# Two-layer transformer trunk with four sequence mixers and gated feed-forward blocks

A Trainium2 kernel in Tile, and a series of changes to it. Each change is traced through the code, then its result is given.

The kernel keeps 256 tokens of width 1024 in `xs` and runs two layers of norm, input projection, four mixers, output projection and gated feed-forward. The projection, feed-forward and some mixer products use operands split into a rounded high part and a remainder, and `product` issues three TensorE matmuls for each pair into PSUM. PSUM's eight banks are shared out as four `mm`, three `aux` and one `pv`. ScalarE and VectorE evacuate banks and compute the softmax, gate and split steps, GpSimd takes some SBUF elementwise work, and weights stream through the four-deep `wraw`, `whi` and `wlo` rings. The framework orders instructions by the tiles they read and write, and a ring slot passes on only when its earlier tile's last access is done.

## The inputs

The reference program's inputs, by name, type and shape:

~~~text
x: float32 [1, 256, 1024]
norm_mix: float32 [2, 1024]
w_in: float32 [2, 1024, 2964]
nsa_cmp_pos: float32 [2, 2, 32, 64]
nsa_cmp_w: float32 [2, 2, 2048, 64]
diff_lambda: float32 [2, 4, 32]
diff_norm: float32 [2, 64]
mlstm_conv_w: float32 [2, 4, 256]
mlstm_conv_b: float32 [2, 256]
mlstm_wq: float32 [2, 4, 64, 64]
mlstm_wk: float32 [2, 4, 64, 64]
mlstm_gate_b: float32 [2, 2, 4]
mlstm_norm: float32 [2, 256]
w_out: float32 [2, 1024, 1024]
norm_ffn: float32 [2, 1024]
w_gate: float32 [2, 1024, 2816]
w_up: float32 [2, 1024, 2816]
w_down: float32 [2, 2816, 1024]
norm_final: float32 [1024]
~~~

## The kernel

This version passes the check below. Parts that the changes do not touch are left out, as marked.

~~~python
import math
from contextlib import ExitStack
import numpy as np
import concourse.bass as bass
import concourse.tile as tile
from concourse import mybir
from concourse._compat import with_exitstack
F32 = mybir.dt.float32
F32R = mybir.dt.float32r
BF = mybir.dt.bfloat16
AF = mybir.ActivationFunctionType
OP = mybir.AluOpType
AX = mybir.AxisListType
PSUM = bass.MemoryType.PSUM
P = 128
SEQ = 256
D = 1024
NH = 4
HD = 64
KB = D // P
D_IN = 2964
D_FF = 2816
NFB = D_FF // P
DEPTH = 2
EPS = 1e-6
WARM = 11
NPOS = (1, 1, 0)
QB = 7
NS = 6
PB = 4
NCMP = 15
NEG = -1e30
_SRC = dict(aq=(0, 256), kc=(256, 64), vc=(320, 64), ks=(384, 64), vs=(448, 64), kw=(512, 64), vw=(576, 64),
            ag=(640, 12), bq=(652, 256), bk=(908, 256), bv=(1164, 256), cu=(1420, 256), cv=(1676, 256),
            ci=(1932, 4), cf=(1936, 4), co=(1940, 256), dq=(2196, 256), dk=(2452, 256), dv=(2708, 256))
_ORDER = ['aq', 'ks', 'kw', 'kc', 'vc', 'vs', 'vw', 'ag', 'ci', 'cf', 'cu', 'cv', 'co',
          'bq', 'bk', 'dq', 'dk', 'bv', 'dv']
COL = {}
_c = 0
for _n in _ORDER:
    COL[_n] = _c
    _c += _SRC[_n][1]
CHUNKS = [(c, min(512, D_IN - c)) for c in range(0, D_IN, 512)]
FSEG = [(0, 256)] + [(256 + 512 * i, 512) for i in range(5)]
GORD = [0, 2, 1, 3]
_KC = dict(cos64=128, sin64=128, cadd=30, c01=30, bdk=2, bd60=4, selk=30, selv=120, cos32=64, sin32=64, mdiag=128,
           moff=128)
KOFF = {}
# ... lines 49 to 52 left out
KCOLS = _c
KEARLY = KOFF['cos32']
_KB = dict(ident=128, causal=256, mdil=256, causalT=128)
BOFF = {}
# ... lines 57 to 60 left out
BCOLS = _c
@with_exitstack
def trunk(ctx, tc, x, xt, w_in, w_out, w_gu, w_dn, gains, gfin, cmpw, chan, rowp, ident_d, kf, kb, out):
    nc = tc.nc
    V, S, G, T = nc.vector, nc.scalar, nc.gpsimd, nc.tensor
    const = ctx.enter_context(tc.tile_pool(name="const", bufs=1))
    par = ctx.enter_context(tc.tile_pool(name="par", bufs=1))
    wp = ctx.enter_context(tc.tile_pool(name="wp", bufs=2))
    work = ctx.enter_context(tc.tile_pool(name="work", bufs=1))
    sm = ctx.enter_context(tc.tile_pool(name="sm", bufs=2))
    ps = ctx.enter_context(tc.tile_pool(name="ps", bufs=1, space=PSUM))
    def mmbank(name):
        return ps.tile([P, 512], F32, name=name, tag="mm", bufs=4)
    def aux(name):
        return ps.tile([P, 512], F32, name=name, tag="aux", bufs=3)
    def pvbank(name):
        return ps.tile([P, 512], F32, name=name, tag="pv", bufs=1)
    xs = const.tile([P, 2, D], F32, name="xs")
    ident = const.tile([P, P], F32, name="ident")
    kft = const.tile([P, KCOLS], F32, name="kft")
    kbt = const.tile([P, BCOLS], BF, name="kbt")
    gain = const.tile([P, DEPTH, 2, KB], F32, name="gain")
    S.dma_start(gain, gains)
    def kc(n, rows=P):
        return kft[0:rows, KOFF[n]:KOFF[n] + _KC[n]]
    def kbc(n):
        return kbt[:, BOFF[n]:BOFF[n] + _KB[n]]
    bigp = ctx.enter_context(tc.tile_pool(name="bigp", bufs=1))
    cur = {}
    slot = [0]
    def t4():
        i = 2 * D_IN + slot[0] % NS * 1024
        slot[0] += 1
        return cur['big'][:, i:i + 1024]
    def q512(name, dt=F32):
        return work.tile([P, 2, SEQ], dt, name=name, tag="q512", bufs=QB)
    def w512(name):
        return work.tile([P, 512], F32, name=name, tag="w512", bufs=4)
    def w256(name):
        return work.tile([P, NH, HD], F32, name=name, tag="w256", bufs=4)
    def halves(name):
        return [work.tile([P, 2, SEQ], F32R, name=name + str(i), tag="oT", bufs=8) for i in range(2)]
    wz = work.tile([P, D], BF, name="sq", bufs=1)[:, 0:512]
    V.memset(wz, 0.0)
    wb = aux("warm")
    for _ in range(WARM):
        T.matmul(wb, wz[:, 0:P], wz, start=True, stop=True)
    tz = const.tile([P, 1], BF, name="tz")
    S.activation(tz, wz[:, 0:1], AF.Tanh)
    nhalf = const.tile([P, 8], F32, name="nhalf")
    V.memset(nhalf, -0.5)
    uT = const.tile([P, 2, 260], F32, name="uT")
    G.memset(uT[:, :, 0:3], 0.0)
    v1c = const.tile([P, 2, NH, HD + 1], F32, name="v1c")
    v1d = const.tile([P, 2, NH, HD + 1], F32, name="v1d")
    for v in (v1c, v1d):
        G.memset(v[:, :, :, HD:HD + 1], 1.0)
    def bcast(ap):
        return ap.partition_broadcast(P)
    pars = []
    def load_positions(l):
        d = {'ch': par.tile([P, 554], F32, name="chan")}
        nc.sync.dma_start(d['ch'][:, 0:32], chan[l, :, 0:32])
        d['posr'] = d['ch'][:, 0:32].rearrange("p (q m c) -> p q m c", q=8, m=2)
        return d
    def load_params(l, d):
# ... lines 127 to 130 left out
        rw = par.tile([P, 456], F32, name="rowp")
# ... lines 132 to 137 left out
        lp = par.tile([P, 2, 32], F32, name="lp")
        ls = par.tile([P, 2], F32, name="ls")
        V.tensor_tensor(out=lp, in0=d['lamv'][:, 0:4:2, :], in1=d['lamv'][:, 1:4:2, :], op=OP.mult)
        V.tensor_reduce(out=ls, in_=lp, op=OP.add, axis=AX.X)
        le = par.tile([P, 2], F32, name="le")
        S.activation(le, ls, AF.Exp)
        d['nlam'] = par.tile([P, 1], F32, name="nlam")
        V.scalar_tensor_tensor(out=d['nlam'], in0=le[:, 1:2], scalar=-lam_init, in1=le[:, 0:1],
                               op0=OP.add, op1=OP.subtract)
        d['subg'] = par.tile([P, HD], F32, name="subg")
        V.tensor_scalar(d['subg'], d['dnorm'], 1.0 - lam_init, None, op0=OP.mult)
        d['hgh'] = par.tile([P, 256], F32, name="hgh")
        V.tensor_scalar(d['hgh'], d['mnorm'], 0.5, None, op0=OP.mult)
    def weight_unit(src, gn=None, parts=1):
        n = src.shape[-1]
        raw = wp.tile([P, 1024], F32, name="wraw", bufs=4)
        hi = wp.tile([P, 1024], F32R, name="whi", bufs=4)
        lo = wp.tile([P, 1024], F32R, name="wlo", bufs=4)
        for i in range(parts):
            c = slice(i * n // parts, (i + 1) * n // parts)
            nc.sync.dma_start(raw[:, c], src[:, c])
        if gn is None:
            S.activation(hi[:, :n], raw[:, :n], AF.Copy)
            V.tensor_tensor(out=lo[:, :n], in0=raw[:, :n], in1=hi[:, :n].bitcast(F32), op=OP.subtract)
            return hi, lo
        w = n // gn.shape[1]
        for k in range(gn.shape[1]):
            c = slice(k * w, (k + 1) * w)
            S.activation(hi[:, c], raw[:, c], AF.Copy, scale=gn[:, k:k + 1])
            V.scalar_tensor_tensor(out=lo[:, c], in0=raw[:, c], scalar=gn[:, k:k + 1], in1=hi[:, c].bitcast(F32),
                                   op0=OP.mult, op1=OP.subtract)
        return hi, lo
    def product(acc, xh, xl, wh, wl, first, last):
        T.matmul(acc, xh, wh, start=first, stop=False)
        T.matmul(acc, xh, wl, start=False, stop=False)
        T.matmul(acc, xl, wh, start=False, stop=last)
    def rstd_of(ms, shape, name):
        e = sm.tile([P] + shape, F32, name=name + "e")
        r = sm.tile([P] + shape, F32, name=name)
        n = 1
        for s in shape:
            n *= s
        G.tensor_scalar(e, ms, EPS, None, op0=OP.add)
        nh = nhalf[:, :n]
        if len(shape) == 2:
            nh = nh.rearrange("p (a b) -> p a b", a=shape[0])
        G.tensor_tensor(out=r, in0=e, in1=nh, op=OP.pow)
        return r
    def norm_tiles():
        hs = [work.tile([P, 4, SEQ], F32R, name="hT", bufs=2) for _ in range(2)]
        ls = [work.tile([P, 4, SEQ], F32R, name="lT", bufs=2) for _ in range(2)]
        return hs, ls, [(hs[k // 4][:, k % 4], ls[k // 4][:, k % 4]) for k in range(KB)]
    def norm_rstd(t, tag):
        sq = work.tile([P, D], BF, name="sq", bufs=1)
        ms = sm.tile([P, 1], F32, name="ms" + tag)
        S.activation(sq, xs[:, t, :], AF.Square, scale=1.0 / 32.0, accum_out=ms)
        return rstd_of(ms, [1], f"rstd{tag}{t}")
    def norm_in(tag):
        hs, ls, xT = norm_tiles()
        rs = []
        def part(t):
            tt = slice(t * P, (t + 1) * P)
            for h in range(2):
                pt = aux("xT")
                for j in range(4):
                    T.transpose(pt[:, j * P:(j + 1) * P], xs[:, t, (4 * h + j) * P:(4 * h + j + 1) * P], ident)
                p4 = heads(pt, 4)
                last = S.activation(hs[h][:, :, tt], p4, AF.Copy)
                V.tensor_tensor(out=ls[h][:, :, tt], in0=p4, in1=hs[h][:, :, tt].bitcast(F32), op=OP.subtract)
            if t:
                with tc.issue_after(last.ins):
                    rs.extend(norm_rstd(t, tag) for t in range(2))
        return xT, rs, part
    def rope(eng, zsrc, n, hd, t, dst, twice=()):
        c = kc('cos64' if hd == 32 else 'cos32').rearrange("p (t d) -> p t d", t=2)[:, t, :]
        s = kc('sin64' if hd == 32 else 'sin32').rearrange("p (t d) -> p t d", t=2)[:, t, :]
        w = 2 * hd
        t2 = w512("rope2")[:, :n * w].rearrange("p (n w) -> p n w", n=n)
        eng.tensor_tensor(out=dst, in0=zsrc, in1=c[:, None, :].to_broadcast([P, n, w]), op=OP.mult)
        eng.tensor_tensor(out=t2[:, :, 0:hd], in0=zsrc[:, :, hd:w],
                          in1=s[:, None, 0:hd].to_broadcast([P, n, hd]), op=OP.mult)
        eng.tensor_tensor(out=t2[:, :, hd:w], in0=zsrc[:, :, 0:hd],
                          in1=s[:, None, hd:w].to_broadcast([P, n, hd]), op=OP.mult)
        if not twice:
            eng.tensor_tensor(out=dst, in0=dst, in1=t2, op=OP.add)
        for a, b, out in twice:
            bc = [P, b - a, 2, w]
            eng.tensor_tensor(out=out.rearrange("p (n c w) -> p n c w", c=2, w=w),
                              in0=dst[:, a:b, None, :].to_broadcast(bc), in1=t2[:, a:b, None, :].to_broadcast(bc),
                              op=OP.add)
    def heads(ap, n):
        return ap.rearrange("p (n w) -> p n w", n=n)
    def split(shape, src, name, tag="split"):
        n = int(np.prod(shape[1:]))
        w, bufs = (288, 2) if tag == "split" else (256, 4)
        hi, lo = (work.tile([P, w], F32R, name=name, tag=tag, bufs=bufs)[0:shape[0], 0:n] for _ in range(2))
        if len(shape) == 3:
            hi, lo = (heads(a, shape[1]) for a in (hi, lo))
        S.activation(hi, src, AF.Copy)
        V.tensor_tensor(out=lo, in0=src, in1=hi.bitcast(F32), op=OP.subtract)
        return hi, lo
    def mixer_a(l, z, d):
        def zc(n, t, w):
            return z[:, t, COL[n]:COL[n] + w]
        pc = aux("cT")
        for t in range(2):
            T.transpose(pc[:, t * P:(t + 1) * P], zc('kc', t, P), ident)
        ext = w512("ext")[:, 0:288].rearrange("p (q m n) -> p q m n", q=8, m=2)
        V.tensor_copy(ext[:, :, :, 16:18], d['posr'])
        pv5 = pc[:, 0:256].rearrange("p (a q r) -> p q a r", a=16, q=8, r=2)
        for m in range(2):
            for half in range(2):
                dst, src = ext[64 * half:64 * half + 64, :, m, 0:16], pv5[64 * m:64 * m + 64, :, :, half]
                if half == m:
                    S.activation(dst, src, AF.Copy)
                else:
                    V.tensor_copy(dst, src)
        eh, el = split([P, 8, 36], ext.rearrange("p q m n -> p q (m n)"), "exts")
        py = aux("yT")
        for u in range(2):
            wh, wl = cur['cmpw'][u]
            for i in range(4):
                p, cs = 4 * u + i, slice(i * 256, (i + 1) * 256)
                product(py[0:36, 0:256], eh[:, p], el[:, p], wh[:, cs], wl[:, cs], p == 0, p == 7)
        yk = w512("yk")[0:36, 0:256].rearrange("p (a b d) -> p a b d", a=2, b=2)
        yv = work.tile([36, 2, HD], F32, name="yv")
        S.activation(yk, heads(py[0:36, 0:128], 2)[:, :, None, :].to_broadcast([36, 2, 2, HD]), AF.Copy)
        V.tensor_copy(yv, heads(py[0:36, 128:256], 2))
        pk = aux("kcs")
        selk, selv = heads(kc('selk', 36), 2), heads(kc('selv', 36), 2)
        for c in range(2):
            T.matmul(pk[:, 0:NCMP], yk[:, c].rearrange("p a d -> p (a d)"), selk[:, c], start=(c == 0), stop=(c == 1))
        for c in range(2):
            T.matmul(pk[0:60, 256:320], selv[:, c], yv[:, c], start=(c == 0), stop=(c == 1))
        kcb = work.tile([P, 2, NCMP], F32, name="kcb")
        V.tensor_tensor(out=kcb, in0=pk[:, None, 0:NCMP].to_broadcast([P, 2, NCMP]),
                        in1=kc('bdk')[:, :, None].to_broadcast([P, 2, NCMP]), op=OP.mult)
        vcb = heads(w512("vcb")[0:60, 0:256], NH)
        V.tensor_tensor(out=vcb, in0=pk[0:60, None, 256:320].to_broadcast([60, NH, HD]),
                        in1=kc('bd60', 60)[:, :, None].to_broadcast([60, NH, HD]), op=OP.mult)
        vcs = split([60, NH * HD], vcb.rearrange("p h d -> p (h d)"), "vcs", "w256")
        pq = aux("qT0")
        for t in range(2):
            for b in range(2):
                T.transpose(pq[:, b * SEQ + t * P:b * SEQ + (t + 1) * P], zc('aq', t, 256)[:, b * P:(b + 1) * P], ident)
        q0 = q512("q0")
        S.activation(q0, heads(pq, 2), AF.Copy, scale=0.125)
        pcs = aux("cs")
        for t in range(2):
            for b in range(2):
                T.matmul(pcs[:, (t * 2 + b) * 30:(t * 2 + b + 1) * 30], q0[:, b, t * P:(t + 1) * P],
                         kcb.rearrange("p a n -> p (a n)"), start=True, stop=True)
        gs = work.tile([P, 2, 12], F32, name="gs")
        S.activation(gs, z[:, :, COL['ag']:COL['ag'] + 12], AF.Tanh, scale=0.5)
        V.tensor_scalar(gs, gs, 0.5, 0.5, op0=OP.mult, op1=OP.add)
        def m4(n):
            return kc(n).rearrange("p (t n) -> p t n", t=2)
        cs = work.tile([P, 2, NH, NCMP], F32, name="cs")
        nm = sm.tile([P, 2, NH], F32, name="cnm")
# ... lines 297 to 306 left out
        zz = sm.tile([P, 2, NH], F32, name="czz")
# ... lines 308 to 324 left out
        for t in range(2):
# ... lines 326 to 332 left out
            for m in range(2):
                T.transpose(pkk[:, (2 * t + m) * P:(2 * t + m + 1) * P], kd[:, m * P:(m + 1) * P], ident)
        qs = [q512("qTa", F32R) for _ in range(2)]
        kh = q512("kTa", F32R).rearrange("p s (m k) -> p s m k", m=2)
        kl = q512("kTa", F32R)[0:64].rearrange("p s (m k) -> p s m k", m=2)
        for i in range(2):
            p3 = heads(pr[i], 2)
            S.activation(qs[i], p3, AF.Copy, scale=0.125)
            V.scalar_tensor_tensor(out=qs[i][64:P], in0=p3[64:P], scalar=0.125, in1=qs[i][64:P].bitcast(F32),
                                   op0=OP.mult, op1=OP.subtract)
        k4 = pkk.rearrange("p (s m k) -> p s m k", s=2, m=2)
        S.activation(kh, k4, AF.Copy)
        V.tensor_tensor(out=kl, in0=k4[0:64], in1=kh[0:64].bitcast(F32), op=OP.subtract)
        return qs, kh, kl, gs, oc
    def mixer_a2(l, z, d):
        qs, kh, kl, gs, oc = cur['a']
        def zc(n, t, w):
            return z[:, t, COL[n]:COL[n] + w]
        vh, vl = split([P, 2, P], z[:, :, COL['vs']:COL['vs'] + P], "va")
        hi, lo = halves("oT")
        g4 = gs[:, :, 4:12].rearrange("p t (m b r) -> p t r b m", m=2, b=2)
        for t in range(2):
            ns = t + 1
            tt = slice(t * P, (t + 1) * P)
            po = heads(pvbank("oa"), 4)
            for r in range(2):
                pm = t4().rearrange("p (b m k) -> p b m k", b=2, m=2)
                zs = sm.tile([P, 2, 2], F32, name="zsa")
                nma = sm.tile([P, 2, 2], F32, name="nma")
                for b in range(2):
                    h = 2 * b + r
                    if t == 1 or b == 0:
                        bank = aux("sa")
                    off = 0 if t else b * 256
                    sc = bank[:, off:off + 256 * ns]
                    qh = qs[h // 2][:, h % 2, t * P:(t + 1) * P]
                    T.matmul(sc, qh, kh[:, 0:ns].rearrange("p s m k -> p (s m k)"), start=True, stop=False)
                    T.matmul(sc, qh[0:64], kl[:, 0:ns].rearrange("p s m k -> p (s m k)"), start=False, stop=False)
                    T.matmul(sc[:, 256 * t:], kbc('ident'), kbc('causal'), start=False, stop=True)
                    s4 = sc.rearrange("p (s m k) -> p m s k", s=ns, m=2)
                    V.tensor_reduce(out=nma[:, b], in_=s4, op=OP.max, axis=AX.XY, negate=True)
                    for m in range(2):
                        S.activation(pm[:, b, m, 0:ns * P].rearrange("p (s k) -> p s k", s=ns), s4[:, m], AF.Exp,
# ... lines 376 to 378 left out
                for b in range(2):
                    for m in range(2):
                        V.tensor_scalar(pm[:, b, m, 0:ns * P], pm[:, b, m, 0:ns * P], zs[:, b, m:m + 1], None,
                                        op0=OP.mult)
                for s in range(ns):
                    pt = aux("pTa")
                    for b in range(2):
                        for m in range(2):
                            i = 2 * b + m
                            T.transpose(pt[:, i * P:(i + 1) * P], pm[:, b, m, s * P:(s + 1) * P], ident)
                    p4 = pt.rearrange("p (b m k) -> p b m k", b=2, m=2)
                    ph, pl = (work.tile([P, 2, 2, P], F32R, name="pTa", bufs=PB) for _ in range(2))
                    S.activation(ph, p4, AF.Copy)
                    V.tensor_tensor(out=pl, in0=p4, in1=ph.bitcast(F32), op=OP.subtract)
                    for m in range(2):
                        c = slice(m * HD, (m + 1) * HD)
                        product(po[0:HD, 2 * r:2 * r + 2], vh[:, s, c], vl[:, s, c], ph[:, :, m], pl[:, :, m],
                                s == 0 and m == 0, s == ns - 1 and m == 1)
            for r in range(2):
                a = oc[64 * r:64 * r + 64, :, tt]
                V.tensor_tensor(out=a, in0=po[0:HD, 2 * r:2 * r + 2], in1=a, op=OP.add)
            S.activation(hi[:, :, tt], oc[:, :, tt], AF.Copy)
            V.tensor_tensor(out=lo[:, :, tt], in0=oc[:, :, tt], in1=hi[:, :, tt].bitcast(F32), op=OP.subtract)
        return hi, lo
    def mixer_c(l, z, d, o):
        ci = COL['ci']
        gt = sm.tile([P, 2, 8], F32, name="gt")
        V.tensor_tensor(out=gt, in0=z[:, :, ci:ci + 8], in1=d['gateb'][:, None, :].to_broadcast([P, 2, 8]), op=OP.add)
        fa = sm.tile([P, 2, NH], F32, name="fa")
        S.activation(fa, gt[:, :, 4:8], AF.Abs)
        S.activation(fa, fa, AF.Exp, scale=-1.0)
        w = sm.tile([P, 2, NH], F32, name="lw")
        V.tensor_scalar(w, fa, 2.0, None, op0=OP.add)
        V.reciprocal(out=w, in_=w)
        V.tensor_tensor(out=w, in0=w, in1=fa, op=OP.mult)
        w2 = sm.tile([P, 2, NH], F32, name="lw2")
        V.tensor_tensor(out=w2, in0=w, in1=w, op=OP.mult)
        pl = sm.tile([P, 2, NH], F32, name="lpl")
# ... lines 417 to 420 left out
        lf = sm.tile([P, 2, NH], F32, name="lf")
# ... lines 422 to 442 left out
        gm = sm.tile([P, 2, 8], F32, name="gm")
        V.tensor_copy(gm, pb[:, 0:16].rearrange("p (t n) -> p t n", t=2))
        emt = sm.tile([P, 2, NH], F32, name="emt")
# ... lines 446 to 472 left out
        for r in range(2):
# ... lines 474 to 484 left out
            for st in range(2):
                n = 256 if st == 0 else 128
                pS = aux("sC")
                for b in range(2):
                    T.matmul(pS[:, b * n:(b + 1) * n], kT[q, b, st * P:(st + 1) * P], qT[q, b, 256 - n:256],
                             start=True, stop=True)
                e = er[:, :, (0 if st == 0 else 256):(256 if st == 0 else 384)]
                V.tensor_tensor(out=e, in0=heads(pS[:, 0:2 * n], 2), in1=e, op=OP.mult)
        cv = COL['cv']
        for t in range(2):
            G.tensor_copy(v1c[:, t, :, 0:HD], heads(z[:, t, cv:cv + 256], 4))
        og = q512("og")
        S.activation(og, z[:, :, COL['co']:COL['co'] + 256], AF.Tanh, scale=0.5)
        V.scalar_tensor_tensor(out=og, in0=og, scalar=1.0, in1=d['hgh'][:, None, :].to_broadcast([P, 2, 256]),
                               op0=OP.add, op1=OP.mult)
        for t in range(2):
            po = pvbank("oc")
            for h in range(NH):
                dst = po[:, h * 65:(h + 1) * 65]
                e = em[h % 2][:, h // 2]
                if t == 0:
                    T.matmul(dst, e[:, 0:128], v1c[:, 0, h, :], start=True, stop=True)
                else:
                    T.matmul(dst, e[:, 128:256], v1c[:, 0, h, :], start=True, stop=False)
                    T.matmul(dst, e[:, 256:384], v1c[:, 1, h, :], start=False, stop=True)
            p4 = heads(po[:, 0:260], 4)
            den = sm.tile([P, NH], F32, name="den")
            S.activation(den, p4[:, :, HD], AF.Abs)
            V.tensor_tensor(out=den, in0=den, in1=emt[:, t], op=OP.max)
            V.reciprocal(out=den, in_=den)
            hh = w256("hh")
            V.tensor_tensor(out=hh, in0=p4[:, :, 0:HD], in1=den[:, :, None].to_broadcast([P, NH, HD]), op=OP.mult)
            sq = w256("hsq")
            S.activation(sq, hh, AF.Square, scale=0.125)
            ms = sm.tile([P, NH], F32, name="hms")
# ... lines 520 to 522 left out
            G.tensor_tensor(out=heads(o[:, t], 4), in0=hh, in1=rr[:, :, None].to_broadcast([P, NH, HD]),
                            op=OP.mult)
    def qk_T(z, col, n, hd, scale, tag, eng):
        pq = aux("qT" + tag)
        pk = aux("kT" + tag)
# ... lines 528 to 538 left out
    def mixer_b(l, z, d, o):
        qT, kT = qk_T(z, COL['bq'], 16, 16, 32.0 ** -0.5, "b", G)
        for t in range(2):
            n = P * (t + 1)
            am = heads(t4(), 4)
            for i in range(2):
                zb = sm.tile([P, 2, 2], F32, name="zb")
                nmb = sm.tile([P, 2, 2], F32, name="nmb")
# ... lines 547 to 581 left out
            ms = sm.tile([P, NH], F32, name="bms")
# ... lines 583 to 586 left out
    def mixer_d(l, z, d, o):
# ... lines 588 to 590 left out
        for t in range(2):
            n = P * (t + 1)
            pm = heads(t4(), 4)
            nmd = sm.tile([P, 2, 2], F32, name="nmd")
# ... lines 595 to 606 left out
            for s in range(t + 1):
                pt = aux("dT")
                for h in range(NH):
                    T.transpose(pt[:, h * P:(h + 1) * P], pm[:, h, s * P:(s + 1) * P], ident)
                mul = kc('mdiag' if s == t else 'moff')
                V.tensor_tensor(out=dT[:, s], in0=heads(pt, 4), in1=mul[:, None, :].to_broadcast([P, NH, P]), op=OP.mult)
            po = pvbank("od")
            for h in range(NH):
                for s in range(t + 1):
                    T.matmul(po[:, h * 65:(h + 1) * 65], dT[:, s, h, :], v1d[:, s, h, :], start=(s == 0), stop=(s == t))
            p4 = heads(po[:, 0:260], 4)
            rz = sm.tile([P, NH], F32, name="rzd")
            V.reciprocal(out=rz, in_=p4[:, :, HD])
            V.tensor_tensor(out=heads(o[:, t], 4), in0=p4[:, :, 0:HD],
                            in1=rz[:, :, None].to_broadcast([P, NH, HD]), op=OP.mult)
    selrow = const.tile([36, NH, P], F32R, name="selrow")
    negm = const.tile([36, 384], F32R, name="negm")
    def load_consts():
        nc.sync.dma_start(kft[:, KEARLY:], kf[:, KEARLY:])
        for a in (selrow.rearrange("p h n -> p (h n)"), negm):
            V.tensor_scalar(a, ident[0:36, 0:1].to_broadcast([36, a.shape[1]]), 0.0, None, op0=OP.mult)
        for r in (0, 32):
            V.tensor_copy(selrow[r:r + 4], ident[r:r + 4, r:r + 4, None].to_broadcast([4, NH, P]))
    d = None
    for l in range(DEPTH):
        if l == 0:
            hs, ls, hT = norm_tiles()
            rs = []
        cur['big'] = bigp.tile([P, 2 * D_IN + NS * 1024], F32, name="zbig", tag="big")
        z = cur['big'][:, 0:2 * D_IN].rearrange("p (t c) -> p t c", t=2)
        oT = [None] * 4
        def finish(i, o):
            pt = aux("oT")
            for t in range(2):
                for b in range(2):
                    T.transpose(pt[:, b * SEQ + t * P:b * SEQ + (t + 1) * P], o[:, t, b * P:(b + 1) * P], ident)
            hi, lo = oT[i] = halves("oT")
            S.activation(hi, heads(pt, 2), AF.Copy)
            V.tensor_tensor(out=lo, in0=heads(pt, 2), in1=hi.bitcast(F32), op=OP.subtract)
        def group(i, f):
            o = work.tile([P, 2, 256], F32, name="o", bufs=2)
            f(l, z, d, o)
            return o
        def first_x(u):
            raw = w512("xT")
            nc.sync.dma_start(raw, xt[:, u * 512:(u + 1) * 512])
            h, lw = (a[u // 2][:, 2 * (u % 2):2 * (u % 2) + 2] for a in (hs, ls))
            S.activation(h, heads(raw, 2), AF.Copy)
            V.tensor_tensor(out=lw, in0=heads(raw, 2), in1=h.bitcast(F32), op=OP.subtract)
        def columns(src, gn, w, accs, xT, first, ahead=None):
            units = []
            for u in range(KB // 2):
                if ahead:
                    ahead(u)
                units.append(weight_unit(src[:, u * 2 * w:(u + 1) * 2 * w], gn[:, 2 * u:2 * u + 2],
                                         2 if ahead is first_x and u == 0 else 1))
            steps = [(u, t) for u in range(KB // 2) for t in range(2)]
            if first:
                steps.sort(key=lambda v: v[1])
            for u, t in steps:
                wh, wl = units[u]
                for k in range(2):
                    kk = 2 * u + k
                    xh, xl = (a[:, t * P:(t + 1) * P] for a in xT[kk])
                    cs = slice(k * w, (k + 1) * w)
                    product(accs[t], xh, xl, wh[:, cs], wl[:, cs], kk == 0, kk == KB - 1)
        zacc = []
        def to_z(c):
            c0, w = CHUNKS[c]
            for t in range(2):
                S.activation(z[:, t, c0:c0 + w], zacc[c][t], AF.Copy, scale=rs[t])
        def rest_x(u):
            if u == 1:
                for t in range(2):
                    nc.sync.dma_start(xs[:, t], x[t * P:(t + 1) * P])
                nc.sync.dma_start(ident, ident_d)
                rs.extend(norm_rstd(t, "m") for t in range(2))
                to_z(0)
        def rest_par(u):
            nonlocal d
            if u == 0:
                d = load_positions(0)
                nc.sync.dma_start(kft[:, :KEARLY], kf[:, :KEARLY])
                nc.sync.dma_start(kbt, kb)
            if u == 3:
                load_params(0, d)
                load_consts()
                cur['a'] = mixer_a(l, z, d)
        for c, (c0, w) in enumerate(CHUNKS):
            zacc.append([mmbank(f"zp{t}")[:, 0:w] for t in range(2)])
            columns(w_in[l, :, 8 * c0:8 * (c0 + w)], gain[:, l, 0], w, zacc[c], hT, l > 0 and c == 0,
                    None if l else {0: first_x, 1: rest_x, 2: rest_par}.get(c))
            if c == 1:
                cur['cmpw'] = [weight_unit(cmpw[l, :, u * 1024:(u + 1) * 1024]) for u in range(2)]
            if l or c:
                to_z(c)
            if c == 1 and l:
                cur['a'] = mixer_a(l, z, d)
            if c == 2:
                oc = group(1, mixer_c)
                oT[0] = mixer_a2(l, z, d)
        finish(1, oc)
        ob = group(2, mixer_b)
        od = group(3, mixer_d)
        finish(2, ob)
        finish(3, od)
        def wide(src, opair, nblk, name, part):
            acc = [[mmbank(f"{name}{t}{h}") for h in range(2)] for t in range(2)]
            def step(kk, t, h, w):
                xh, xl = (a[:, t * P:(t + 1) * P] for a in opair(kk))
                cs = slice(h * 512, (h + 1) * 512)
                product(acc[t][h], xh, xl, w[0][:, cs], w[1][:, cs], kk == 0, kk == nblk - 1)
            tail = nblk - 4
            for kk in range(tail):
                w = weight_unit(src[:, kk * D:(kk + 1) * D])
                for t in range(2):
                    for h in range(2):
                        step(kk, t, h, w)
            ws = [weight_unit(src[:, kk * D:(kk + 1) * D]) for kk in range(tail, nblk)]
            for t in range(2):
                for h in range(2):
                    for kk in range(tail, nblk):
                        if part and (t, h, kk - tail) == NPOS:
                            part(0)
                        step(kk, t, h, ws[kk - tail])
                    xx = xs[:, t, h * 512:(h + 1) * 512]
                    V.tensor_tensor(out=xx, in0=acc[t][h], in1=xx, op=OP.add)
            if part:
                part(1)
        hT, rs, part = norm_in("f")
        wide(w_out[l], lambda kk: [a[:, kk % 2] for a in oT[kk // 2]], KB, "op", part)
        if l + 1 < DEPTH:
            d = load_positions(l + 1)
            load_params(l + 1, d)
        else:
            gf = work.tile([P, D], F32, name="gfin", tag="hT", bufs=2)
            nc.sync.dma_start(gf, bcast(gfin[0]))
        rh = [sm.tile([P, 1], F32, name=f"rh{t}") for t in range(2)]
        r2 = [sm.tile([P, 1], F32, name=f"r2{t}") for t in range(2)]
        for t in range(2):
            G.tensor_scalar(rh[t], rs[t], 0.5, None, op0=OP.mult)
            G.tensor_tensor(out=r2[t], in0=rh[t], in1=rs[t], op=OP.mult)
        gT = bigp.tile([P, NFB * 2 * SEQ], F32R, name="gT", tag="big").rearrange("p (k a t) -> p k a t", a=2, k=NFB)
        off = 0
        blk = 0
        for si, (f0, fw) in enumerate(FSEG):
            nb = 2 if fw == 512 else 1
            acc = [[mmbank(f"f{i}{t}") for t in range(2)] for i in range(nb)]
            for i in range(nb):
                columns(w_gu[l, :, off:off + 4096], gain[:, l, 1], 512, acc[i], hT, si == 0)
                off += 4096
            nk = fw // P
            for t in range(2):
                ga = acc[0][t][:, 0:fw]
                ua = acc[1][t] if nb == 2 else acc[0][t][:, 256:512]
                th = w512("fth")[:, 0:fw]
                S.activation(th, ga, AF.Tanh, scale=rh[t])
                V.scalar_tensor_tensor(out=th, in0=th, scalar=1.0, in1=ga, op0=OP.add, op1=OP.mult)
                V.scalar_tensor_tensor(out=th, in0=th, scalar=r2[t], in1=ua, op0=OP.mult, op1=OP.mult)
                pt = aux("gTp")
                for j in range(nk):
                    T.transpose(pt[:, j * P:(j + 1) * P], th[:, j * P:(j + 1) * P], ident)
                pv = pt[:, 0:fw].rearrange("p (j t) -> p j t", j=nk)
                hi, lo = (gT[:, blk:blk + nk, i, t * P:(t + 1) * P] for i in range(2))
                S.activation(hi, pv, AF.Copy)
                V.tensor_tensor(out=lo, in0=pv, in1=hi.bitcast(F32), op=OP.subtract)
            blk += nk
        part = None
        if l + 1 < DEPTH:
            hT, rs, part = norm_in("m")
        wide(w_dn[l], lambda kk: [gT[:, kk, i] for i in range(2)], NFB, "dn", part)
    for t in range(2):
        ms = sm.tile([P, 2], F32, name="msfin")
        ys = []
        for h in range(2):
            hs = slice(h * 512, (h + 1) * 512)
            sq = work.tile([P, D], BF, name="sq", bufs=1)[:, hs]
            S.activation(sq, xs[:, t, hs], AF.Square, scale=1.0 / 32.0, accum_out=ms[:, h:h + 1])
            ys.append(w512("y"))
            if h == 0:
                G.tensor_tensor(out=ys[h], in0=xs[:, t, hs], in1=gf[:, hs], op=OP.mult)
        e = sm.tile([P, 1], F32, name="efin")
        V.scalar_tensor_tensor(out=e, in0=ms[:, 0:1], scalar=EPS, in1=ms[:, 1:2], op0=OP.add, op1=OP.add)
        r = sm.tile([P, 1], F32, name="rfin")
        G.tensor_tensor(out=r, in0=e, in1=nhalf[:, 0:1], op=OP.pow)
        S.activation(ys[0], ys[0], AF.Copy, scale=r)
        V.scalar_tensor_tensor(out=ys[1], in0=xs[:, t, hs], scalar=r, in1=gf[:, hs], op0=OP.mult, op1=OP.mult)
        for h, q in ((0, S), (1, nc.sync)):
            q.dma_start(out[t * P:(t + 1) * P, h * 512:(h + 1) * 512], ys[h])
def _consts():
    import ml_dtypes
    kf = np.zeros((P, KCOLS), np.float32)
    def put(n, a):
        a = np.asarray(a, np.float32)
        kf[:a.shape[0], KOFF[n]:KOFF[n] + _KC[n]] = a.reshape(a.shape[0], -1)
# ... lines 802 to 809 left out
    def mult(rel):
        return ((rel >= 0) * ((rel <= 128) * 1.0 + (rel % 4 == 0) * 1.0 + (rel % 16 == 0) * 1.0))
# ... lines 812 to 822 left out
    for m, n in enumerate(('selk', 'selv')):
# ... lines 824 to 827 left out
        put(n, np.tile(e[:, :, None], (1, 1, NH if m else 1, 1)))
# ... lines 829 to 831 left out
    kb[:, BOFF['causal']:BOFF['causal'] + 256] = np.tile(tm, (1, 2))
# ... lines 833 to 842 left out
    def blocks(w, segs):
        L, r, _ = w.shape
        w4 = w.reshape(L, r // P, P, -1).transpose(0, 2, 1, 3)
        return c(np.concatenate([w4[..., s].reshape(L, P, -1) for s in segs], axis=-1))
# ... lines 847 to 876 left out
_ARGS = ['x', 'xt', 'w_in', 'w_out', 'w_gu', 'w_dn', 'gains', 'gfin', 'cmpw', 'chan', 'rowp', 'ident', 'kf', 'kb']
def kernel(**inputs):
# ... lines 879 to 883 left out
    for n in _ARGS:
        arrays[f"in_{n}_dram"] = a[n]
        args.append(nc.dram_tensor(f"in_{n}_dram", a[n].shape, mybir.dt.from_np(a[n].dtype), kind="ExternalInput").ap())
    args.append(nc.dram_tensor("out_0_dram", (SEQ, D), F32, kind="ExternalOutput").ap())
# ... lines 888 to 892 left out
~~~

## The check

Each version is built for the chip and then run in the instruction-level simulator with its race detector on. The run must end, and the outputs must be finite and agree with the reference within bounds. A version can fail by a data race (a PSUM bank conflict among them), a semaphore race, a deadlock, NaN or inf, wrong values, a read of memory that it has not written, or a refusal by the build. The simulator fills memory that was never written with NaN and refuses most reads of bytes that still belong to an earlier tile. Tile gives a tile its slot at its first write; tiles of one tag take their slots in the order in which the code first writes them, while other ready work may be reordered; a deadlock over slots is found when the kernel is built.

## Change 1, to the kernel above

~~~diff
--- before.py
+++ after.py
@@ -107,6 +107,8 @@
         T.matmul(wb, wz[:, 0:P], wz, start=True, stop=True)
     tz = const.tile([P, 1], BF, name="tz")
     S.activation(tz, wz[:, 0:1], AF.Tanh)
+    ones = const.tile([P, P], F32, name="ones")
+    V.memset(ones, 1.0)
     nhalf = const.tile([P, 8], F32, name="nhalf")
     V.memset(nhalf, -0.5)
     uT = const.tile([P, 2, 260], F32, name="uT")
@@ -670,6 +672,16 @@
                     xh, xl = (a[:, t * P:(t + 1) * P] for a in xT[kk])
                     cs = slice(k * w, (k + 1) * w)
                     product(accs[t], xh, xl, wh[:, cs], wl[:, cs], kk == 0, kk == KB - 1)
+        def columns_T(src, gn, accs, xT):
+            for u in range(KB // 2):
+                wh, wl = weight_unit(src[:, u * 1024:(u + 1) * 1024], gn[:, 2 * u:2 * u + 2])
+                for k in range(2):
+                    kk = 2 * u + k
+                    xh, xl = xT[kk]
+                    for j in range(4):
+                        cs = slice(k * 512 + j * P, k * 512 + (j + 1) * P)
+                        product(accs[j], wh[:, cs], wl[:, cs], xh, xl, kk == 0 and j % 2 == 0,
+                                kk == KB - 1 and j % 2 == 1)
         zacc = []
         def to_z(c):
             c0, w = CHUNKS[c]
@@ -710,7 +722,7 @@
         od = group(3, mixer_d)
         finish(2, ob)
         finish(3, od)
-        def wide(src, opair, nblk, name, part):
+        def wide(src, opair, nblk, name, part, rows=None):
             acc = [[mmbank(f"{name}{t}{h}") for h in range(2)] for t in range(2)]
             def step(kk, t, h, w):
                 xh, xl = (a[:, t * P:(t + 1) * P] for a in opair(kk))
@@ -741,40 +753,40 @@
         else:
             gf = work.tile([P, D], F32, name="gfin", tag="hT", bufs=2)
             nc.sync.dma_start(gf, bcast(gfin[0]))
-        rh = [sm.tile([P, 1], F32, name=f"rh{t}") for t in range(2)]
-        r2 = [sm.tile([P, 1], F32, name=f"r2{t}") for t in range(2)]
-        for t in range(2):
-            G.tensor_scalar(rh[t], rs[t], 0.5, None, op0=OP.mult)
-            G.tensor_tensor(out=r2[t], in0=rh[t], in1=rs[t], op=OP.mult)
+        dg = w256("dg").rearrange("p a b -> p (a b)")
+        for t in range(2):
+            V.tensor_scalar(dg[:, t * P:(t + 1) * P], ident, rs[t], 0.5, op0=OP.mult, op1=OP.mult)
+        pb = aux("rsb")
+        T.matmul(pb[:, 0:SEQ], ones, dg, start=True, stop=True)
+        rsb = work.tile([P, SEQ], F32, name="rsb")
+        S.activation(rsb, pb[:, 0:SEQ], AF.Copy)
         gT = bigp.tile([P, NFB * 2 * SEQ], F32R, name="gT", tag="big").rearrange("p (k a t) -> p k a t", a=2, k=NFB)
         off = 0
         blk = 0
         for si, (f0, fw) in enumerate(FSEG):
             nb = 2 if fw == 512 else 1
-            acc = [[mmbank(f"f{i}{t}") for t in range(2)] for i in range(nb)]
+            banks = [mmbank(f"f{i}") for i in range(2 * nb)]
+            accs = [b[:, i:i + SEQ] for b in banks for i in (0, SEQ)]
             for i in range(nb):
-                columns(w_gu[l, :, off:off + 4096], gain[:, l, 1], 512, acc[i], hT, si == 0)
+                columns_T(w_gu[l, :, off:off + 4096], gain[:, l, 1], accs[4 * i:4 * i + 4], hT)
                 off += 4096
             nk = fw // P
-            for t in range(2):
-                ga = acc[0][t][:, 0:fw]
-                ua = acc[1][t] if nb == 2 else acc[0][t][:, 256:512]
-                th = w512("fth")[:, 0:fw]
-                S.activation(th, ga, AF.Tanh, scale=rh[t])
-                V.scalar_tensor_tensor(out=th, in0=th, scalar=1.0, in1=ga, op0=OP.add, op1=OP.mult)
-                V.scalar_tensor_tensor(out=th, in0=th, scalar=r2[t], in1=ua, op0=OP.mult, op1=OP.mult)
-                pt = aux("gTp")
-                for j in range(nk):
-                    T.transpose(pt[:, j * P:(j + 1) * P], th[:, j * P:(j + 1) * P], ident)
-                pv = pt[:, 0:fw].rearrange("p (j t) -> p j t", j=nk)
-                hi, lo = (gT[:, blk:blk + nk, i, t * P:(t + 1) * P] for i in range(2))
-                S.activation(hi, pv, AF.Copy)
-                V.tensor_tensor(out=lo, in0=pv, in1=hi.bitcast(F32), op=OP.subtract)
+            for j in range(0, nk, 2):
+                ga, ua = (heads(banks[i], 2) for i in (j // 2, (j + nk) // 2))
+                hg = heads(w512("hg"), 2)
+                th = heads(w512("fth"), 2)
+                V.tensor_tensor(out=hg, in0=ga, in1=rsb[:, None, :].to_broadcast([P, 2, SEQ]), op=OP.mult)
+                S.activation(th, hg, AF.Tanh)
+                V.scalar_tensor_tensor(out=th, in0=th, scalar=1.0, in1=hg, op0=OP.add, op1=OP.mult)
+                V.tensor_tensor(out=th, in0=th, in1=ua, op=OP.mult)
+                hi, lo = (gT[:, blk + j:blk + j + 2, i] for i in range(2))
+                S.activation(hi, th, AF.Copy)
+                G.tensor_tensor(out=lo, in0=th, in1=hi.bitcast(F32), op=OP.subtract)
             blk += nk
-        part = None
+        part, rows = None, rs
         if l + 1 < DEPTH:
             hT, rs, part = norm_in("m")
-        wide(w_dn[l], lambda kk: [gT[:, kk, i] for i in range(2)], NFB, "dn", part)
+        wide(w_dn[l], lambda kk: [gT[:, kk, i] for i in range(2)], NFB, "dn", part, rows)
     for t in range(2):
         ms = sm.tile([P, 2], F32, name="msfin")
         ys = []
~~~

The feed-forward gate and up products are now computed transposed by `columns_T`, two 256-column accumulators to a bank, with half the row scale broadcast through `rsb` and `rows` handed to `wide`. Two things are to be checked: whether a start flag on even `j` alone opens both halves of each bank correctly, and whether the up half still receives its factor of `rs` before the residual add.

`accs` cuts each bank into columns 0:256 and 256:512, so even `j` is the lower half and odd `j` the upper. At `kk == 0` the three matmuls of `j = 0` precede those of `j = 1` on TensorE. The Trainium skill ("PSUM — Partial Sum Buffer") states that matmuls complete in program order, that a start clears the written-bits of the whole 2 KiB bank, and that a later matmul without it overwrites where the bit is clear. The odd half opens by overwriting, and the group has no second start in that bank, so both halves hold.

`rsb` carries 0.5·rs, and `hg` is `ga` times `rsb`. What reaches `gT` is (tanh(hg) + 1)·hg·ua, with one factor of rs outside the tanh. The kernel above multiplies by `r2`, which is 0.5·rs², so two.

`rows` brings `rs` into `wide`, but the whole body of `wide` is printed and multiplies nothing by it: the residual is `V.tensor_tensor(out=xx, in0=acc[t][h], in1=xx, op=OP.add)`. Each token's feed-forward term enters `xs` short of one rs, in both layers.

Verdict: it gives wrong values.

Result: the version gave wrong values.

~~~text
output 0 (1, 256, 1024): relative error 8.509e-01 (under 2e-2 is asked for); farthest at (0, 229, 427): -16.879297256469727 for 18.27498435974121
~~~

## Change 2, to the kernel above

~~~diff
--- before.py
+++ after.py
@@ -348,13 +348,16 @@
         qs, kh, kl, gs, oc = cur['a']
         def zc(n, t, w):
             return z[:, t, COL[n]:COL[n] + w]
-        vh, vl = split([P, 2, P], z[:, :, COL['vs']:COL['vs'] + P], "va")
+        zv = z[:, :, COL['vs']:COL['vs'] + P].rearrange("p s (m d) -> p s m d", m=2)
+        v4 = vz[:, :, 1:9].rearrange("p i (s m c) d -> p i s m c d", s=2, m=2)[:, :, :, :, 0]
+        S.activation(v4[:, 0], zv, AF.Copy)
+        V.tensor_tensor(out=v4[:, 1], in0=zv, in1=v4[:, 0].bitcast(F32), op=OP.subtract)
         hi, lo = halves("oT")
         g4 = gs[:, :, 4:12].rearrange("p t (m b r) -> p t r b m", m=2, b=2)
         for t in range(2):
             ns = t + 1
             tt = slice(t * P, (t + 1) * P)
-            po = heads(pvbank("oa"), 4)
+            po = heads(pvbank("oa")[:, 0:SEQ], 2)
             for r in range(2):
                 pm = t4().rearrange("p (b m k) -> p b m k", b=2, m=2)
                 zs = sm.tile([P, 2, 2], F32, name="zsa")
@@ -391,12 +394,11 @@
                     S.activation(ph, p4, AF.Copy)
                     V.tensor_tensor(out=pl, in0=p4, in1=ph.bitcast(F32), op=OP.subtract)
                     for m in range(2):
-                        c = slice(m * HD, (m + 1) * HD)
-                        product(po[0:HD, 2 * r:2 * r + 2], vh[:, s, c], vl[:, s, c], ph[:, :, m], pl[:, :, m],
-                                s == 0 and m == 0, s == ns - 1 and m == 1)
-            for r in range(2):
-                a = oc[64 * r:64 * r + 64, :, tt]
-                V.tensor_tensor(out=a, in0=po[0:HD, 2 * r:2 * r + 2], in1=a, op=OP.add)
+                        c = 2 * (2 * s + m) + 1 - r
+                        vh, vl = (vz[:, i, c:c + 2].rearrange("p c d -> p (c d)") for i in range(2))
+                        product(po, vh, vl, ph[:, :, m], pl[:, :, m], r == 0 and s == 0 and m == 0,
+                                r == 1 and s == ns - 1 and m == 1)
+            V.tensor_tensor(out=oc[:, :, tt], in0=po, in1=oc[:, :, tt], op=OP.add)
             S.activation(hi[:, :, tt], oc[:, :, tt], AF.Copy)
             V.tensor_tensor(out=lo[:, :, tt], in0=oc[:, :, tt], in1=hi[:, :, tt].bitcast(F32), op=OP.subtract)
         return hi, lo
@@ -619,12 +621,14 @@
             V.reciprocal(out=rz, in_=p4[:, :, HD])
             V.tensor_tensor(out=heads(o[:, t], 4), in0=p4[:, :, 0:HD],
                             in1=rz[:, :, None].to_broadcast([P, NH, HD]), op=OP.mult)
+    vz = const.tile([P, 2, 9, HD], F32R, name="vz")
     selrow = const.tile([36, NH, P], F32R, name="selrow")
     negm = const.tile([36, 384], F32R, name="negm")
     def load_consts():
         nc.sync.dma_start(kft[:, KEARLY:], kf[:, KEARLY:])
         for a in (selrow.rearrange("p h n -> p (h n)"), negm):
             V.tensor_scalar(a, ident[0:36, 0:1].to_broadcast([36, a.shape[1]]), 0.0, None, op0=OP.mult)
+        V.tensor_scalar(vz[:, :, 0:9:2], ident[:, 0:1].to_broadcast([P, 2, 5, HD]) , 0.0, None, op0=OP.mult)
         for r in (0, 32):
             V.tensor_copy(selrow[r:r + 4], ident[r:r + 4, r:r + 4, None].to_broadcast([4, NH, P]))
     d = None
~~~

In `mixer_a2` the `vs` values go into alternate blocks of a constant tile `vz`, zeroed in `load_consts`, and both `r` accumulate into one 128-partition `po` that is added to `oc` once. Two things are to be checked: whether each window `vz[:, i, c:c + 2]` pairs values with zeros on the rows that `r` owns, and whether one start flag per `t` serves the whole accumulation in `po`.

`v4` places the values for (s, m) at block 1 + 4s + 2m of `vz`: blocks 1, 3, 5 and 7. `load_consts`, called at `u == 3` of chunk 2 ahead of `mixer_a2`, zeroes blocks 0, 2, 4, 6 and 8 of both parts, and `v4` never addresses those, so they stay zero in layer 1. With `c = 2 * (2 * s + m) + 1 - r`, `r = 0` takes blocks 4s+2m+1 and 4s+2m+2, values then zeros. `r = 1` takes 4s+2m and 4s+2m+1, zeros then values. The window's columns become partitions of `po`, so `r` owns rows 64r to 64r+63, the rows of `oc` that the replaced add used.

Every window has 128 columns and every `ph[:, :, m]` has 2 × 128, so each matmul writes all 128 partitions and 256 columns of `po`. Per `t` there are 12·ns matmuls, 12 or 24, and only the first carries a start. By the Trainium skill ("PSUM — Partial Sum Buffer") that one overwrites and the others add. Scores and transposes go to `aux` banks, so their starts leave this bank alone, and the add into `oc` follows the last matmul.

Verdict: it passes the check.

Result: the version passed the check.

## Change 3, on top of change 2

~~~diff
--- before.py
+++ after.py
@@ -628,7 +628,6 @@
         nc.sync.dma_start(kft[:, KEARLY:], kf[:, KEARLY:])
         for a in (selrow.rearrange("p h n -> p (h n)"), negm):
             V.tensor_scalar(a, ident[0:36, 0:1].to_broadcast([36, a.shape[1]]), 0.0, None, op0=OP.mult)
-        V.tensor_scalar(vz[:, :, 0:9:2], ident[:, 0:1].to_broadcast([P, 2, 5, HD]) , 0.0, None, op0=OP.mult)
         for r in (0, 32):
             V.tensor_copy(selrow[r:r + 4], ident[r:r + 4, r:r + 4, None].to_broadcast([4, NH, P]))
     d = None
~~~

The change removes from `load_consts` the instruction that writes zero to the even blocks of `vz`. Two things are to be checked: whether the odd blocks of `vz` are written through `v4` before the matmuls of each layer read them, and whether every even block that the windows `vz[:, i, c:c + 2]` cover holds zero when `product` reads it.

At the top of `mixer_a2`, ScalarE writes `v4[:, 0]` and VectorE writes `v4[:, 1]`. `v4` covers blocks 1, 3, 5 and 7 of both parts. Every `product` in `mixer_a2` comes later in the code and reads the same tile, so the framework makes it wait for both writes. The odd blocks are in place.

`vz` was brought in whole by the version it starts from, where it has three writers: those two and `V.tensor_scalar(vz[:, :, 0:9:2], ...)`. With the third gone, blocks 0, 2, 4, 6 and 8 have no writer. The first product has `t`, `r`, `s` and `m` all 0, so `c` is 1 and the window is blocks 1 and 2. Of the 128 columns in `vh`, 64 are written and 64 never were.

`T.matmul(acc, xh, wh, start=first, stop=False)` takes that window as its stationary operand and reads unwritten bytes of `vz`. A chip would be harmed too: leftover bytes in block 2 would be summed into rows 64 to 127 of `po` and added to `oc`.

Verdict: it reads memory that it has not written, or goes out of bounds.

Result: the version read memory that it had not written, or went out of bounds.

~~~text
RuntimeError: Attempt to read data for sbuf tensor vz_106 (id: 17) accessed memory that's partially uninitialized
~~~

## Change 4, to the kernel above

~~~diff
--- before.py
+++ after.py
@@ -498,7 +498,7 @@
         V.scalar_tensor_tensor(out=og, in0=og, scalar=1.0, in1=d['hgh'][:, None, :].to_broadcast([P, 2, 256]),
                                op0=OP.add, op1=OP.mult)
         for t in range(2):
-            po = pvbank("oc")
+            po = aux("oc")
             for h in range(NH):
                 dst = po[:, h * 65:(h + 1) * 65]
                 e = em[h % 2][:, h // 2]
~~~

In `mixer_c` the output accumulator `po` is taken from the three `aux` banks instead of the single `pv` bank. Two things are to be checked: whether an `aux` bank can always be released for `po` without waiting on work that itself needs `po`, and whether the four head groups keep their sums in that bank until the reads through `p4` are done.

The eight PSUM banks stay divided as four `mm`, three `aux` and one `pv`. Ahead of `po`, `mixer_c` takes an `aux` bank named `sC` for each `r` and `st`, four in turn. Each is drained by the VectorE multiply into `e`, a slice of `er`, whose 2 × 384 columns exceed the 512 that every PSUM tile of this kernel has, and so lie in SBUF. The matmuls into `po` need `em` and `v1c`, and its readers `den` and `hh` write `sm` and `w256` tiles. None of these takes an `aux` bank, so a `po` that holds one reaches its release alone. The second pass takes a further bank of the three, and the `sa` and `pTa` tiles of `mixer_a2` queue behind both.

Each head writes 65 columns, 260 of the bank's 512. At `t = 0` a head is one matmul; at `t = 1` it is two consecutive ones. A start clears bits over the bank but leaves data, and the Trainium skill ("TensorE: Matmul & The Clock Gate") states that matmuls complete in program order. All of them write one bank of one tile, so the framework keeps them in the code's order, and each head's sum is finished before the next head's start, and the bank passes on only after both reads through `p4`.

Verdict: it passes the check.

Result: the version passed the check.
